# A change to a kernel

A Trainium2 kernel in Tile. Each change is traced through the code before it is run; then its result is given, and at the end why.

## The inputs

From the reference program:

~~~python
D_MODEL = 1024
BATCH = 1
SEQ = 1024
DEPTH = 1
ATT_HEADS = 8
ATT_QK_DIM = 64
ATT_V_DIM = 2 * ATT_QK_DIM
ATT_QK_WIDTH = ATT_HEADS * 2 * ATT_QK_DIM
ATT_WIDTH = ATT_HEADS * ATT_V_DIM
Q_BLOCK = 128
REL_BUCKETS = 32
REL_MAX_DIST = 128
SSM_INNER = 2 * D_MODEL
SSM_HEAD_DIM = 64
SSM_HEADS = SSM_INNER // SSM_HEAD_DIM
SSM_GROUPS = 8
SSM_HEADS_PER_GROUP = SSM_HEADS // SSM_GROUPS
SSM_STATE = 128
SSM_CONV = 4
SSM_CHUNK = 256
SSM_CONV_DIM = SSM_INNER + 2 * SSM_GROUPS * SSM_STATE
N_BRANCH = 2
EPS = 1e-6
SPLITS = (ATT_QK_WIDTH, ATT_QK_WIDTH, ATT_WIDTH, ATT_WIDTH,
          SSM_INNER, SSM_CONV_DIM, SSM_HEADS, N_BRANCH * D_MODEL)
D_IN_PROJ = sum(SPLITS)
SPLIT_IDX = [int(v) for v in np.cumsum(SPLITS)[:-1]]
kernel_name = "hybrid_diffattn_mamba2_gated_parallel"
~~~

The reference program's inputs, by name, type and shape:

~~~text
x: float32 [1, 1024, 1024]
g_pre: float32 [1, 1024]
w_in: float32 [1, 1024, 12320]
att_lambda_q1: float32 [1, 64]
att_lambda_k1: float32 [1, 64]
att_lambda_q2: float32 [1, 64]
att_lambda_k2: float32 [1, 64]
att_subln_g: float32 [1, 128]
rel_bias: float32 [32, 8]
conv_w: float32 [1, 4, 4096]
conv_b: float32 [1, 4096]
dt_bias: float32 [1, 32]
a_log: float32 [1, 32]
d_skip: float32 [1, 32]
ssm_norm_g: float32 [1, 2048]
w_att_proj: float32 [1, 1024, 1024]
w_ssm_proj: float32 [1, 2048, 1024]
w_out: float32 [1, 1024, 1024]
g_post: float32 [1, 1024]
~~~

## The kernel

This version passes the check below. Parts that the changes do not touch are left out, as marked.

~~~python
import math
from contextlib import ExitStack
import numpy as np
import concourse.bass as bass
import concourse.tile as tile
from concourse import mybir
from concourse._compat import with_exitstack
F32 = mybir.dt.float32
F32R = mybir.dt.float32r
I32 = mybir.dt.int32
AF = mybir.ActivationFunctionType
ALU = mybir.AluOpType
AX = mybir.AxisListType
P = 128
D = 1024
S = 1024
NT = S // P
KT = D // P
HEADS = 8
DK = 64
DV = 128
NBUCKET = 32
MAX_DIST = 128
INNER = 2048
SH = 32
SG = 8
HG = 4
PH = 64
NS = 128
CONV = 4
EPS = 1e-6
LAMBDA_INIT = 0.8 - 0.6 * math.exp(-0.3 * 0)
OQ, OK, OV, OG = 0, 1024, 2048, 3072
OZ = 4096
OX = OZ + INNER
OB = OX + INNER
OC = OB + SG * NS
ODT = OC + SG * NS
OM = ODT + SH
NEAR = 384
ORDERED = {getattr(mybir.EngineType, e) for e in ('PE','DVE')}
CI, CU, CM, CE = 0, 128, 256, 384
NCONST = CE + NEAR
def shape_constants():
    c = np.zeros((P, NCONST), np.float32)
    i = np.arange(P)
    c[:, CI:CI + P] = np.eye(P)
    c[:, CU:CU + P] = i[:, None] <= i[None, :]
    c[:, CM:CM + P] = 1.0
    exact = NBUCKET // 2
    for m in range(NEAR):
        d = 255 - m
        if d < 0:
            c[NBUCKET, CE + m] = -1e30
            continue
        b = d
        if d >= exact:
            big = math.log(d / exact) / math.log(MAX_DIST / exact) * (NBUCKET - exact)
            b = min(exact + int(big + 1e-9), NBUCKET - 1)
        c[b, CE + m] += 1.0
        c[NBUCKET - 1, CE + m] -= 1.0
    return c
@with_exitstack
def tile_hybrid_layer(ctx: ExitStack, tc: tile.TileContext, x, g_pre, w_in, lq1, lk1, lq2, lk2,
                      subln_g, rel_bias, conv_w, conv_b, dt_bias, a_log, d_skip, ssm_g,
                      w_att, w_ssm, w_out, g_post, consts, out):
    nc = tc.nc
    x, out = x[0], out[0]
    w_in, w_att, w_ssm, w_out = w_in[0], w_att[0], w_ssm[0], w_out[0]
    conv_w = conv_w[0]
    const = ctx.enter_context(tc.tile_pool(name="const", bufs=1))
    dram = ctx.enter_context(tc.tile_pool(name="dram", bufs=1, space=bass.MemoryType.DRAM))
    small = ctx.enter_context(tc.tile_pool(name="small", bufs=4))
    psp = ctx.enter_context(tc.tile_pool(name="psp", bufs=2, space=bass.MemoryType.PSUM))
    pss = ctx.enter_context(tc.tile_pool(name="pss", bufs=2, space=bass.MemoryType.PSUM))
    pst = ctx.enter_context(tc.tile_pool(name="pst", bufs=2, space=bass.MemoryType.PSUM))
    nc.scalar.preload_act_table_set("exp_and_others")
    def f32(t):
        return t.bitcast(F32)
    def split(h, l, src, eng=None):
        nc.scalar.activation(h, src, AF.Copy)
        (eng or nc.vector).tensor_tensor(l, src, f32(h), op=ALU.subtract)
    def rsqrt(v, n, name):
        y = small.tile([P, n], F32, tag=f"rs_y{n}", name=f"rsy_{name}")
        t = small.tile([P, n], F32, tag=f"rs_t{n}", name=f"rst_{name}")
        nc.vector.tensor_scalar(y.bitcast(I32), v.bitcast(I32), -0.5, 1597463007.0, op0=ALU.mult, op1=ALU.add)
        for _ in range(3):
            nc.vector.tensor_tensor(t, y, y, op=ALU.mult)
            nc.vector.scalar_tensor_tensor(t, t, -0.5, v, op0=ALU.mult, op1=ALU.mult)
            nc.vector.scalar_tensor_tensor(y, t, 1.5, y, op0=ALU.add, op1=ALU.mult)
        return y
    def rms(ss, n, count, eps, name):
        v = small.tile([P, n], F32, tag=f"rs_v{n}", name=f"rsv_{name}")
        nc.vector.tensor_scalar(v, ss, 1.0 / count, eps, op0=ALU.mult, op1=ALU.add)
        return rsqrt(v, n, name)
    hTH = const.tile([P, KT, S], F32R, tag="hTH", name="hTH")
    hTL = const.tile([P, KT, S], F32R, tag="hTL", name="hTL")
    cst = const.tile([P, CE], F32, tag="cst", name="cst")
    ident, tri, ones = cst[:, CI:CI + P], cst[:, CU:CU + P], cst[:, CM:CM + P]
    grow = const.tile([KT + 1, P], F32, tag="grow", name="grow")
    gcol = const.tile([P, KT + 1], F32, tag="gcol", name="gcol")
    subg = const.tile([P, 1], F32, tag="subg", name="subg")
    neg_lam = const.tile([P, 1], F32, tag="neg_lam", name="neg_lam")
    near_d = dram.tile([HEADS, NEAR], F32, name="near_d")
    pe_scope = ExitStack()
    wts_scope = ExitStack()
    wts = wts_scope.enter_context(tc.tile_pool(name="wts", bufs=2))
    posts = []
    now = [0]
    def post(n, fn):
        item = [now[0] + n, fn]
        posts.append(item)
        return item
    def run(item):
        if item in posts:
            posts.remove(item)
            item[1]()
    def tick():
        now[0] += 1
        for item in [i for i in posts if i[0] <= now[0]]:
            run(item)
    def flush():
        while posts:
            run(min(posts, key=lambda i: i[0]))
    def load_cols(w, row0, col0, width, tag, name, off=0, wh=None, wl=None, eng=None, after=2, raws=None):
        if wh is None:
            wh = wts.tile([P, KT, width], F32R, tag=tag + "h", name=name + "h")
            wl = wts.tile([P, KT, width], F32R, tag=tag + "l", name=name + "l")
        for c in range(0, width - off, P):
            n = min(P, width - off - c)
            cols = slice(off + c, off + c + n)
            for i in range(2):
                if raws is None:
                    raw = wts.tile([P, 4, P], F32, tag="raw", bufs=4, name=f"{name}r{off + c}_{i}")
                else:
                    raw = raws(i)
                r0 = row0 + i * 4 * P
                nc.sync.dma_start(raw[:, :, 0:n], w[r0:r0 + 4 * P, col0 + c:col0 + c + n].rearrange("(k p) c -> p k c", p=P))
                post(after + i, lambda raw=raw, i=i, n=n, cols=cols:
                     split(wh[:, i * 4:i * 4 + 4, cols], wl[:, i * 4:i * 4 + 4, cols], raw[:, :, 0:n], eng or nc.gpsimd))
        return wh, wl
    def mm3(ps, terms, first=0, count=None):
        n = 3 * (count or len(terms))
        i = 3 * first
        for (ah, al), (bh, bl) in terms:
            for a, b in ((ah, bh), (ah, bl), (al, bh)):
                nc.tensor.matmul(ps, a, b, start=(i == 0), stop=(i == n - 1))
                i += 1
    def proj_T(w, half, name, rhs=None):
        wh, wl = w
        ps = psp.tile([P, 512], F32, tag="pp", name=name)
        sl = slice(half * 512, half * 512 + 512)
        if rhs is None:
            rhs = [(hTH[:, k, sl], hTL[:, k, sl]) for k in range(KT)]
        else:
            rhs = [(h[:, sl], l[:, sl]) for h, l in rhs]
        terms = [((wh[:, k, :], wl[:, k, :]), rhs[k]) for k in range(KT)]
        mm3(ps, terms[0:4], 0, KT)
        yield
        mm3(ps, terms[4:8], 4, KT)
        return ps
    def proj_N(w, t, n, ps):
        wh, wl = w
        sl = slice(t * P, (t + 1) * P)
        mm3(ps, [((hTH[:, k, sl], hTL[:, k, sl]), (wh[:, k, 0:n], wl[:, k, 0:n])) for k in range(KT)])
    class Stream:
        def __init__(self):
            self.jobs, self.at, self.done, self.owed, self.ahead = [], None, 0, 0.0, 1
        def add(self, load, steps):
            self.jobs.append([load, steps, None, []])
        def load(self, i):
            if i < len(self.jobs) and self.jobs[i][2] is None:
                known = list(posts)
                self.jobs[i][2] = self.jobs[i][0]()
                self.jobs[i][3] = [p for p in posts if p not in known]
        def advance(self):
            if self.at is None:
                for i in range(self.ahead + 1):
                    self.load(self.done + i)
                for item in self.jobs[self.done][3]:
                    run(item)
                self.at = self.jobs[self.done][1](self.jobs[self.done][2])
            try:
                next(self.at)
                tick()
                return True
            except StopIteration:
                self.at = None
                self.done += 1
                return False
        def step(self):
            while self.done < len(self.jobs) and not self.advance():
                pass
        def take(self, n):
            self.owed += n
            while self.owed > 0.5:
                self.step()
                self.owed -= 1.0
        def finish(self, n):
            while self.done < n:
                self.advance()
            self.owed = 0.0
    stream = Stream()
    def parameters(work):
        nc.vector.tensor_scalar(subg, gcol[:, KT:KT + 1], 0.5 * (1.0 - LAMBDA_INIT), None, op0=ALU.mult)
        lam4 = work.tile([P, 4, DK], F32, tag="lam4", name="lam4")
        for i, v in enumerate((lq1, lk1, lq2, lk2)):
            nc.sync.dma_start(lam4[:, i, :], v[0:1, :].broadcast_to([P, DK]))
        lprod = work.tile([P, 2, DK], F32, tag="lprod", name="lprod")
        nc.vector.tensor_tensor(lprod, lam4[:, 0:4:2, :], lam4[:, 1:4:2, :], op=ALU.mult)
        lsum = work.tile([P, 2], F32, tag="lsum", name="lsum")
        nc.vector.tensor_reduce(lsum, lprod, axis=AX.X, op=ALU.add)
        nc.scalar.activation(lsum, lsum, AF.Exp)
        nc.vector.tensor_tensor(neg_lam, lsum[:, 1:2], lsum[:, 0:1], op=ALU.subtract)
        nc.vector.tensor_scalar(neg_lam, neg_lam, -LAMBDA_INIT, None, op0=ALU.add)
        rb = work.tile([NBUCKET + 1, HEADS], F32, tag="rb", name="rb")
        nc.sync.dma_start(rb[0:NBUCKET, :], rel_bias)
        nc.vector.memset(rb[NBUCKET:NBUCKET + 1, :], 1.0)
        onehot = work.tile([NBUCKET + 1, NEAR], F32, name="onehot")
        nc.sync.dma_start(onehot, consts[0:NBUCKET + 1, CE:])
        pb = pst.tile([P, 512], F32, tag="t", name="pb")
        nc.tensor.matmul(pb[0:HEADS, 0:NEAR], rb, onehot, start=True, stop=True)
        near_s = work.tile([HEADS, NEAR], F32, tag="near_s", name="near_s")
        nc.scalar.activation(near_s, pb[0:HEADS, 0:NEAR], AF.Copy)
        nc.scalar.dma_start(near_d, near_s)
    pe_scope.enter_context(tc.manual_schedule(engines=ORDERED))
    heads_scope = ExitStack()
    heads = heads_scope.enter_context(tc.tile_pool(name="heads", bufs=2))
    lo, hi = slice(0, 64), slice(64, 128)
    skew_d = dram.tile([HEADS, P, NEAR], F32, name="skew_d")
    o_d = dram.tile([HEADS, P, S], F32, name="o_d")
    y_d = dram.tile([2 * SG, P, S], F32, name="y_d")
    sig_d = dram.tile([2 * KT, P, S], F32, name="sig_d")
    mix_d = dram.tile([KT, P, S], F32, name="mix_d")
    class Head:
        def __init__(self, h):
            self.h = h
            for tag in ("qs", "kh", "kl"):
                setattr(self, tag, heads.tile([P, 2, S], F32R, tag=tag, name=f"{tag}{h}"))
            self.vv = heads.tile([P, NT, 2 * DV], F32R, tag="vv", name=f"vv{h}")
            self.gg = heads.tile([P, NT, DV], F32, tag="gg", name=f"gg{h}")
        def load_near(self):
            self.near = heads.tile([P, 256], F32, tag="near", name=f"near{self.h}")
            nc.sync.dma_start(skew_d[self.h], near_d[self.h:self.h + 1, :].broadcast_to([P, NEAR]))
            nc.sync.dma_start(self.near, bass.AP(skew_d.tensor, skew_d.offset + self.h * P * NEAR + 127, [[NEAR - 1, P], [1, 256]]))
        def keys(self, w, half):
            kh, kl = self.kh, self.kl
            sl = slice(half * 512, half * 512 + 512)
            ps = yield from proj_T(w, half, f"pk{self.h}_{half}")
            nc.scalar.activation(kh[lo, 0, sl], ps[lo], AF.Copy)
            nc.scalar.activation(kh[hi, 1, sl], ps[hi], AF.Copy)
            def low():
                nc.vector.tensor_tensor(kl[lo, 0, sl], ps[lo], f32(kh[lo, 0, sl]), op=ALU.subtract)
                nc.vector.tensor_tensor(kl[hi, 1, sl], ps[hi], f32(kh[hi, 1, sl]), op=ALU.subtract)
                for part in (kh, kl):
                    nc.sync.dma_start(f32(part[hi, 0, sl]), f32(part[lo, 0, sl]))
                    nc.sync.dma_start(f32(part[lo, 1, sl]), f32(part[hi, 1, sl]))
            post(1, low)
            yield
        def queries(self, w, half):
            qs = self.qs
            sl = slice(half * 512, half * 512 + 512)
            ps = yield from proj_T(w, half, f"pq{self.h}_{half}")
            nc.scalar.activation(qs[lo, 0, sl], ps[lo], AF.Copy, scale=DK ** -0.5)
            nc.scalar.activation(qs[hi, 1, sl], ps[hi], AF.Copy, scale=DK ** -0.5)
            def low():
                nc.vector.scalar_tensor_tensor(qs[hi, 0, sl], ps[lo], DK ** -0.5, f32(qs[lo, 0, sl]), op0=ALU.mult, op1=ALU.subtract)
                nc.vector.scalar_tensor_tensor(qs[lo, 1, sl], ps[hi], DK ** -0.5, f32(qs[hi, 1, sl]), op0=ALU.mult, op1=ALU.subtract)
            post(1, low)
            yield
        def values(self, w):
            vv, gg = self.vv, self.gg
            for t in range(0, NT, 2):
                ps = psp.tile([P, 512], F32, tag="pp", name=f"pv{self.h}_{t}")
                proj_N(w, t, 256, ps[:, 0:256])
                yield
                proj_N(w, t + 1, 256, ps[:, 256:512])
                both = ps.rearrange("p (t c) -> p t c", t=2)
                two = slice(t, t + 2)
                nc.scalar.activation(vv[:, two, 0:DV], both[:, :, 0:DV], AF.Copy)
                nc.scalar.activation(gg[:, two, :], both[:, :, DV:], AF.Tanh, scale=0.5)
                def low(both=both, two=two):
                    nc.vector.tensor_tensor(vv[:, two, DV:], both[:, :, 0:DV], f32(vv[:, two, 0:DV]), op=ALU.subtract)
                    nc.vector.scalar_tensor_tensor(gg[:, two, :], gg[:, two, :], 1.0, both[:, :, DV:], op0=ALU.add, op1=ALU.mult)
                post(1, low)
                yield
    def load_values(h):
        wh = wts.tile([P, KT, 288], F32R, tag="wbh", bufs=1, name=f"wvh{h}")
        wl = wts.tile([P, KT, 288], F32R, tag="wbl", bufs=1, name=f"wvl{h}")
        load_cols(w_in, 0, OV + h * P, P, "", f"wv{h}", wh=wh, wl=wl)
        load_cols(w_in, 0, OG + h * P, 2 * P, "", f"wg{h}", off=P, wh=wh, wl=wl)
        return wh, wl
    def both_halves(steps):
        def run(w):
            for half in range(2):
                yield from steps(w, half)
        return run
    def load_wa(w, row0, col0, name, after=2):
        return lambda: load_cols(w, row0, col0, P, "wa", name, after=after)
    made_heads = {}
    def add_head(h):
        stream.add(load_wa(w_in, 0, OK + h * P, f"wk{h}"), lambda w: both_halves(made_heads[h].keys)(w))
        stream.add(load_wa(w_in, 0, OQ + h * P, f"wq{h}"), lambda w: both_halves(made_heads[h].queries)(w))
        stream.add(lambda: load_values(h), lambda w: made_heads[h].values(w))
    def add_gate(d):
        def steps(w, half):
            pg = yield from proj_T(w, half, f"pg{d}_{half}")
            th = wts.tile([P, 512], F32, tag="gt", name=f"gt{d}_{half}")
            nc.scalar.activation(th, pg, AF.Tanh, scale=0.5)
            nc.scalar.dma_start(sig_d[d, :, half * 512:half * 512 + 512], th)
            yield
        stream.add(load_wa(w_in, 0, OM + d * P, f"wm{d}"), both_halves(steps))
    def load_z(g):
        wh = wts.tile([P, KT, 288], F32R, tag="wbh", bufs=1, name=f"wzh{g}")
        wl = wts.tile([P, KT, 288], F32R, tag="wbl", bufs=1, name=f"wzl{g}")
        load_cols(w_in, 0, OZ + g * 256, 256, "", f"wz{g}", wh=wh, wl=wl)
        if g == 0:
            raws = [work.tile([P, 4, SH], F32, tag="rawd", name=f"wdtr{i}") for i in range(2)]
            load_cols(w_in, 0, ODT, 256 + SH, "", f"wdt{g}", off=256, wh=wh, wl=wl, eng=nc.vector, raws=lambda i: raws[i])
        return wh, wl
    gate_next = iter(range(2 * KT))
    spare = [heads.tile([P, S], F32, tag=tag, name=f"xs_{tag}") for tag in ("qs", "kh")]
    head = Head(0)
    with tc.tile_pool(name="norm", bufs=1, reuse_waits="tile") as work:
        def load_x(half):
            tiles = []
            for t in range(half * 4, half * 4 + 4):
                xt = spare[t - 6] if t >= 6 else work.tile([P, D], F32, tag="xt", bufs=6, name=f"xt{t}")
                nc.sync.dma_start(xt, x[t * P:(t + 1) * P, :])
                tiles.append(xt)
            return tiles
        nc.scalar.dma_start(cst, consts[:, 0:CE])
        nc.scalar.dma_start(grow[0:KT, :], g_pre[0].rearrange("(k p) -> k p", p=P))
        nc.scalar.dma_start(grow[KT:, :], subln_g)
        xs = load_x(0)
        pg = pst.tile([P, 512], F32, tag="t", name="pgcol")
        nc.tensor.transpose(pg[:, 0:KT + 1], grow, ident[0:KT + 1, 0:KT + 1])
        nc.vector.tensor_copy(gcol, pg[:, 0:KT + 1])
        xs += load_x(1)
        first = [load_cols(w_in, 0, OK, P, "wa", "wk0"), load_cols(w_in, 0, OQ, P, "wa", "wq0")]
        sums = [small.tile([P, 4], F32, tag="ss4", name=f"ssx{half}") for half in range(2)]
        def squared(t):
            sq = work.tile([P, D], F32, tag="sq", bufs=1, name=f"sqx{t}")
            nc.scalar.activation(sq, xs[t], AF.Square, accum_out=sums[t // 4][:, t % 4:t % 4 + 1])
        def scaled(half):
            r = rms(sums[half], 4, D, EPS, f"x{half}")
            for j in range(4):
                xt = xs[half * 4 + j]
                nc.vector.tensor_scalar(xt, xt, r[:, j:j + 1], None, op0=ALU.mult)
        def put(half, k, pt):
            sl = slice(half * 512, half * 512 + 512)
            nc.scalar.activation(hTH[:, k, sl], pt, AF.Copy, scale=gcol[:, k:k + 1])
            nc.vector.scalar_tensor_tensor(hTL[:, k, sl], pt, gcol[:, k:k + 1], f32(hTH[:, k, sl]),
                                           op0=ALU.mult, op1=ALU.subtract)
        def turned(half, ks):
            pts = []
            if len(ks) == 2 and ks[0] % 4 == 2:
                both = pss.tile([P, 2, 512], F32, tag="s", name=f"ptx{half}_{ks[0]}")
                pts = [both[:, 0], both[:, 1]]
            else:
                pts = [pst.tile([P, 512], F32, tag="t", name=f"ptx{half}_{k}") for k in ks]
            for k, pt in zip(ks, pts):
                for j in range(4):
                    nc.tensor.transpose(pt[:, j * P:(j + 1) * P], xs[half * 4 + j][:, k * P:(k + 1) * P], ident)
            for k, pt in zip(ks, pts):
                put(half, k, pt)
        for t in range(NT):
            squared(t)
            if t == 3:
                scaled(0)
        turned(0, (0, 1))
        tick()
        tick()
        turned(0, (2, 3))
        tick()
        turned(0, (4, 5))
        turned(0, (6, 7))
        scaled(1)
        stream.add(lambda: load_values(0), head.values)
        for h in range(1, HEADS):
            add_head(h)
            add_gate(next(gate_next))
        for _ in range(7):
            add_gate(next(gate_next))
        for half in range(2):
            for make, w in ((head.keys, first[0]), (head.queries, first[1])):
                for i, _ in enumerate(make(w, half)):
                    if half == 0 and make == head.keys and i == 0:
                        stream.load(0)
                    tick()
            if half == 0:
                for ks in ((0, 1), (2, 3), (4, 5), (6, 7)):
                    stream.step()
                    turned(1, ks)
                parameters(work)
        stream.finish(1)
        head.load_near()
        flush()
    later = []
    def due():
        for item in list(later):
            item[0] -= 1
            if item[0] <= 0:
                later.remove(item)
                item[1]()
    class Block:
        def __init__(self, head, qb, ss):
            self.head, self.qb, self.ss = head, qb, ss
            self.nm = f"{head.h}_{qb}"
        def scores(self):
            head, qb, nm = self.head, self.qb, self.nm
            n = (qb + 1) * P
            qsl = slice(qb * P, (qb + 1) * P)
            parts, negs = [], []
            for l0 in range(0, n, 512):
                width = min(512, n - l0)
                wide = max(width, 256)
                s = pss.tile([P, 2, 512], F32, tag="s", name=f"s{nm}_{l0}")
                for m in range(2):
                    nc.tensor.matmul(s[:, m, 0:wide], head.qs[:, m, qsl], head.kh[:, m, l0:l0 + wide], start=True, stop=False)
                    nc.tensor.matmul(s[:, m, 0:wide], head.qs[:, m, qsl], head.kl[:, m, l0:l0 + wide], start=False, stop=True)
                a = max(n - 256, l0, 0)
                b = l0 + width
                if a < b:
                    j = 256 - (n - a)
                    nc.vector.tensor_tensor(s[:, :, a - l0:b - l0], s[:, :, a - l0:b - l0],
                                            head.near[:, None, j:j + b - a].broadcast_to([P, 2, b - a]), op=ALU.add)
                ng = small.tile([P, 2], F32, tag="ng", name=f"ng{nm}_{l0}")
                nc.vector.tensor_reduce(ng, s[:, :, 0:width], axis=AX.X, op=ALU.max, negate=True)
                parts.append((s, l0, width))
                negs.append(ng)
            neg = negs[0]
            if len(negs) == 2:
                neg = small.tile([P, 2], F32, tag="ng2", name=f"ngm{nm}")
                nc.vector.tensor_tensor(neg, negs[0], negs[1], op=ALU.min)
            self.p = [work.tile([P, 2, 512], F32, tag="p", bufs=4, name=f"p{nm}_{l0}") for _, l0, _ in parts]
            self.parts, self.neg = parts, neg
        def exponentials(self):
            self.sums = small.tile([P, 2, 2], F32, tag="sums", name=f"sums{self.nm}")
            for i, (s, l0, width) in enumerate(self.parts):
                for m in range(2):
                    nc.scalar.activation(self.p[i][:, m, 0:width], s[:, m, 0:width], AF.Exp, bias=self.neg[:, m:m + 1],
                                         accum_out=self.sums[:, i, m:m + 1])
        def combined(self):
            sums, nm = self.sums, self.nm
            den = sums[:, 0, :]
            if len(self.parts) == 2:
                nc.vector.tensor_tensor(den, den, sums[:, 1, :], op=ALU.add)
            self.rec = small.tile([P, 2], F32, tag="rec", bufs=8, name=f"rec{nm}")
            nc.vector.reciprocal(self.rec, den)
            nlam = small.tile([P, 1], F32, tag="nlam", name=f"nlam{nm}")
            nc.vector.scalar_tensor_tensor(nlam, self.rec[:, 1:2], den[:, 0:1], neg_lam, op0=ALU.mult, op1=ALU.mult)
            for i, (_, _, width) in enumerate(self.parts):
                p = self.p[i][:, :, 0:width]
                nc.vector.scalar_tensor_tensor(p[:, 0], p[:, 1], nlam, p[:, 0], op0=ALU.mult, op1=ALU.add)
        def weights(self):
            self.w = []
            for i, k0 in enumerate(range(0, self.qb + 1, 4)):
                m = min(4, self.qb + 1 - k0)
                ah = work.tile([P, 4, P], F32R, tag="ah", bufs=3, name=f"ah{self.nm}_{k0}")
                al = work.tile([P, 4, P], F32R, tag="al", bufs=3, name=f"al{self.nm}_{k0}")
                pt = pst.tile([P, 512], F32, tag="t", name=f"pta{self.nm}_{k0}")
                for j in range(m):
                    nc.tensor.transpose(pt[:, j * P:(j + 1) * P], self.p[i][:, 0, j * P:(j + 1) * P], ident)
                split(ah[:, 0:m, :], al[:, 0:m, :], pt[:, 0:m * P].rearrange("p (a b) -> p a b", b=P))
                self.w += [(ah[:, j, :], al[:, j, :]) for j in range(m)]
        def output(self):
            nm, qb, vv, rec = self.nm, self.qb, self.head.vv, self.rec[:, 0:1]
            po = pst.tile([P, 512], F32, tag="t", name=f"po{nm}")
            for k, (ah, al) in enumerate(self.w):
                nc.tensor.matmul(po[:, 0:256], ah, vv[:, k, :], start=(k == 0), stop=False)
                nc.tensor.matmul(po[:, 0:256], al, vv[:, k, :], start=False, stop=(k == qb))
            self.o = work.tile([P, DV], F32, tag="o", bufs=8, name=f"o{nm}")
            sq = work.tile([P, DV], F32, tag="sqo", bufs=1, name=f"sq{nm}")
            nc.vector.tensor_reduce(self.o, po[:, 0:2 * DV].rearrange("p (t c) -> p c t", t=2), axis=AX.X, op=ALU.add)
            nc.scalar.activation(sq, self.o, AF.Square, scale=rec, accum_out=self.ss)
    def normed(head, part, blocks, ss):
        h = head.h
        r = rms(ss, 4, DV, EPS, f"o{h}_{part}")
        for j, b in enumerate(blocks):
            nc.vector.tensor_tensor(r[:, j:j + 1], r[:, j:j + 1], b.rec[:, 0:1], op=ALU.mult)
        for j, b in enumerate(blocks):
            nc.vector.scalar_tensor_tensor(b.o, b.o, r[:, j:j + 1], head.gg[:, part * 4 + j, :], op0=ALU.mult, op1=ALU.mult)
        def transposed():
            pt = pst.tile([P, 512], F32, tag="t", name=f"pto{h}_{part}")
            for j, b in enumerate(blocks):
                nc.tensor.transpose(pt[:, j * P:(j + 1) * P], b.o, ident)
            oT = work.tile([P, 512], F32, tag="oT", bufs=1, name=f"oT{h}_{part}")
            nc.scalar.activation(oT, pt, AF.Copy, scale=subg)
            nc.scalar.dma_start(o_d[h, :, part * 512:part * 512 + 512], oT)
        later.append([2, transposed])
    with tc.tile_pool(name="attn", bufs=2, reuse_waits="tile") as work:
        before = None
        softmax = [1.0 + 0.3 * qb + 0.4 * (qb >= 4) for qb in range(NT)]
        for h in range(HEADS):
            if h + 1 < HEADS:
                following = made_heads[h + 1] = Head(h + 1)
            else:
                following = None
            steps = 20
            unit = 0.52 * steps / sum(softmax)
            for part in range(2):
                ss = small.tile([P, 4], F32, tag="ss4", name=f"sso{h}_{part}")
                blocks = [Block(head, part * 4 + j, ss[:, j:j + 1]) for j in range(4)]
                for j, block in enumerate(blocks):
                    due()
                    if before:
# ... lines 508 to 515 left out
                    if block.qb >= 4:
                        block.exponentials()
                    if before and j == 0:
                        normed(*ended)
                    stream.take(unit * softmax[block.qb] * 0.6)
                    block.combined()
                    stream.take(unit * softmax[block.qb] * 0.4)
                    before = block
                ended = (head, part, blocks, ss)
            if following:
                following.load_near()
                stream.finish(1 + 4 * (h + 1))
                head = following
        stream.finish(1 + 4 * 7 + 5)
        before.weights()
        stream.take(2)
# ... lines 532 to 538 left out
    with tc.tile_pool(name="bra", bufs=2, reuse_waits="tile") as work:
        rhs = []
        for i in range(HEADS):
            th = work.tile([P, S], F32R, tag="rh", bufs=HEADS, name=f"oTh{i}")
            tl = work.tile([P, S], F32R, tag="rl", bufs=HEADS, name=f"oTl{i}")
            nc.sync.dma_start(f32(tl), o_d[i])
            rhs.append((th, tl))
        gate_jobs = len(stream.jobs)
        def att_steps(d):
            def steps(w, half):
                sl = slice(half * 512, half * 512 + 512)
                th = w[2][half]
                py = yield from proj_T(w[0:2], half, f"pya{d}_{half}", rhs)
                nc.vector.scalar_tensor_tensor(th, th, 1.0, py, op0=ALU.add, op1=ALU.mult)
                nc.sync.dma_start(mix_d[d, :, sl], th)
                yield
            return both_halves(steps)
        def att_load(d):
            def load():
                ths = [work.tile([P, 512], F32, tag="th", bufs=6, name=f"tha{d}_{half}") for half in range(2)]
                for half, th in enumerate(ths):
                    nc.sync.dma_start(th, sig_d[d, :, half * 512:half * 512 + 512])
                return *load_cols(w_att, 0, d * P, P, "wa", f"wpa{d}"), ths
            return load
# ... lines 563 to 576 left out
    scon = ssm_scope.enter_context(tc.tile_pool(name="scon", bufs=1, reuse_waits="tile"))
    dtb = scon.tile([P, SH], F32, tag="dtb", name="dtb")
    nc.sync.dma_start(dtb, dt_bias[0:1, :].broadcast_to([P, SH]))
    aneg = scon.tile([P, SH], F32, tag="aneg", name="aneg")
# ... lines 581 to 583 left out
    dsk = scon.tile([P, SH], F32, tag="dsk", name="dsk")
    nc.sync.dma_start(dsk, d_skip[0:1, :].broadcast_to([P, SH]))
    NCT = (INNER + 2 * SG * NS) // P
    cw = scon.tile([P, CONV * NCT], F32, tag="cw", name="cw")
    cg = scon.tile([P, NCT + 2 * SG], F32, tag="cg", name="cg")
    rows = scon.tile([P, 2, P], F32, tag="rows", name="rows")
# ... lines 590 to 592 left out
    def parameter_columns():
        pw = pst.tile([P, 512], F32, tag="t", name="pw")
        nc.tensor.transpose(pw[:, 0:P], rows[:, 0, :], ident)
        nc.tensor.transpose(pw[:, P:P + NCT + 2 * SG], rows[0:NCT + 2 * SG, 1, :], ident[0:NCT + 2 * SG, 0:NCT + 2 * SG])
        nc.vector.tensor_scalar(cw, pw[:, 0:P], 0.5, None, op0=ALU.mult)
        nc.vector.tensor_scalar(cg[:, 0:NCT], pw[:, P:P + NCT], 0.5, None, op0=ALU.mult)
        nc.vector.tensor_copy(cg[:, NCT:], pw[:, P + NCT:P + NCT + 2 * SG])
    cw3 = cw.rearrange("p (j n) -> p j n", j=CONV)
    cb, gss = cg[:, 0:NCT], cg[:, NCT:]
    dtr = scon.tile([P, NT, SH], F32, tag="dtr", name="dtr")
    dts = scon.tile([P, NT, SH], F32, tag="dts", name="dts")
    acs = scon.tile([P, NT, SH], F32, tag="acs", name="acs")
    eacs = scon.tile([P, NT, SH], F32, tag="eacs", name="eacs")
    elast = scon.tile([P, NT, SH], F32, tag="elast", name="elast")
    dend = scon.tile([P, NT, SH], F32, tag="dend", name="dend")
    arow_d = dram.tile([SH, S], F32, name="arow_d")
    def steps_and_decays():
        n = NT * SH
        flat = lambda t: t.rearrange("p a b -> p (a b)")
        e, z, q = (work.tile([P, n], F32, tag="v", bufs=9, name=f"sp_{i}") for i in "ezq")
# ... lines 613 to 625 left out
        adt = work.tile([P, NT, SH], F32, tag="v", bufs=9, name="adt")
        nc.vector.tensor_tensor(adt, dts, aneg[:, None, :].broadcast_to([P, NT, SH]), op=ALU.mult)
        yield
        pa = pst.tile([P, 512], F32, tag="t", name="pacs")
        nc.tensor.matmul(pa[:, 0:n], tri, flat(adt), start=True, stop=True)
        nc.vector.tensor_copy(flat(acs), pa[:, 0:n])
        pl = pst.tile([P, 512], F32, tag="t", name="plast")
# ... lines 633 to 639 left out
        pr = pss.tile([P, 2, 512], F32, tag="s", name="parow")
        for c in range(NT):
            nc.tensor.transpose(pr[0:SH, c // 4, (c % 4) * P:(c % 4 + 1) * P], acs[:, c, :], ident)
        ar = work.tile([SH, S], F32, tag="sz", name="ar_s")
# ... lines 644 to 646 left out
    class Group:
        def __init__(self, g):
            self.g = g
            self.xT = work.tile([P, 2, S], F32, tag="xT", name=f"xT{g}")
            self.bT = work.tile([P, S], F32, tag="bT", name=f"bT{g}")
            self.cT = work.tile([P, S], F32, tag="cT", name=f"cT{g}")
            self.sz = None
        def convolutions(self):
            g = self.g
            return ((self.bT, 16 + g, "b"), (self.cT, 24 + g, "c"), (self.xT[:, 0, :], 2 * g, "x0"), (self.xT[:, 1, :], 2 * g + 1, "x1"))
        def gate(self, w):
            g = self.g
            self.sz = work.tile([P, NT, 256], F32, tag="sz", name=f"sz{g}")
            count = 1 if g == 0 else 2
            for t in range(0, NT, count):
                ps = psp.tile([P, 512], F32, tag="pp", name=f"pz{g}_{t}")
# ... lines 663 to 677 left out
        def conv_silu(self, ct, dst, name):
            def run(w):
                before = None
                for half in range(2):
                    ps = yield from proj_T(w, half, f"pu{name}_{half}")
                    out_h = dst[:, half * 512:half * 512 + 512]
                    u = work.tile([P, CONV - 1 + 512], F32, tag="u", bufs=3, name=f"u{name}_{half}")
# ... lines 685 to 690 left out
                    def taps(u=u, out_h=out_h):
                        for j in range(CONV - 1):
                            nc.vector.scalar_tensor_tensor(out_h, u[:, j:j + 512], cw3[:, j, ct:ct + 1], out_h, op0=ALU.mult, op1=ALU.add)
                    def gated(u=u, out_h=out_h):
                        nc.vector.scalar_tensor_tensor(out_h, u[:, 0:512], 1.0, out_h, op0=ALU.add, op1=ALU.mult)
# ... lines 696 to 701 left out
    def add_group(g):
        for i, col in enumerate((OB + g * NS, OC + g * NS, OX + g * 256, OX + g * 256 + P)):
            def steps(w, i=i):
                dst, ct, nm = groups[g].convolutions()[i]
                return groups[g].conv_silu(ct, dst, f"{nm}{g}")(w)
            stream.add(load_wa(w_in, 0, col, f"wu{i}_{g}"), steps)
        if g:
            stream.add(lambda: load_z(g), lambda w: groups[g].gate(w))
    def b4(ap):
        return ap[:, :, None].broadcast_to([P, HG, PH])
    def v4(ap):
        return ap.rearrange("p (a b) -> p a b", a=HG)
    class Chunk:
        def __init__(self, group, c, ss):
            self.group, self.c, self.ss = group, c, ss
            self.nm = f"{group.g}_{c}"
            self.tok = slice(c * P, (c + 1) * P)
            self.hs = slice(group.g * HG, (group.g + 1) * HG)
        def decays(self):
            g, c, mt = self.group, self.c, self.mt
            for i in range(HG):
                nc.scalar.activation(mt[:, i, :], mt[:, i, :], AF.Relu, scale=-1.0, bias=acs[:, c, g.g * HG + i:g.g * HG + i + 1])
            nc.scalar.activation(mt, mt, AF.Exp, scale=-1.0)
        def load(self):
            self.mt = work.tile([P, HG, P], F32, tag="mt", bufs=4, name=f"mt{self.nm}")
            nc.scalar.dma_start(self.mt, bass.AP(arow_d.tensor, arow_d.offset + self.group.g * HG * S + self.c * P,
                                               [[0, P], [S, HG], [1, P]]))
        def prepare(self):
            g, c, nm, tok, hs, mt = self.group, self.c, self.nm, self.tok, self.hs, self.mt
            more = c < NT - 1
            px = pst.tile([P, 512], F32, tag="t", name=f"px{nm}")
# ... lines 733 to 737 left out
            self.xb = work.tile([P, 512], F32, tag="xb", bufs=3, name=f"xb{nm}")
# ... lines 739 to 744 left out
            self.xdt = work.tile([P, 256], F32, tag="xdt", bufs=3, name=f"xdt{nm}")
            self.v = work.tile([P, 256], F32, tag="v", bufs=9, name=f"v{nm}")
            if more:
                self.xe = work.tile([P, 256], F32, tag="xe", bufs=3, name=f"xe{nm}")
            cbm = work.tile([P, P], F32, tag="cbm", name=f"cbm{nm}")
            def rest():
                nc.gpsimd.tensor_tensor(v4(self.v), xs, b4(dsk[:, hs]), op=ALU.mult)
                nc.vector.tensor_tensor(cbm, self.xb[:, 384:512], tri, op=ALU.mult)
                nc.vector.tensor_tensor(mt, mt, cbm[:, None, :].broadcast_to([P, HG, P]), op=ALU.mult)
                nc.vector.tensor_tensor(v4(self.xdt), xs, b4(dts[:, c, hs]), op=ALU.mult)
                if more:
                    nc.vector.tensor_tensor(v4(self.xe), xs, b4(dend[:, c, hs]), op=ALU.mult)
            self.rest = post(1, rest)
        def advance(self, state):
            run(self.rest)
            g, c, nm, tok, hs, mt, v = self.group, self.c, self.nm, self.tok, self.hs, self.mt, self.v
            pd = pss.tile([P, 2, 512], F32, tag="s", name=f"pd{nm}")
# ... lines 762 to 769 left out
            if c < NT - 1:
                new = work.tile([P, 256], F32, tag="state", name=f"st{nm}")
# ... lines 772 to 777 left out
            if c > 0:
                yo = work.tile([P, 256], F32, tag="yo", name=f"yo{nm}")
# ... lines 780 to 782 left out
            def squared():
                sq = work.tile([P, 256], F32, tag="sqy", bufs=1, name=f"sqy{nm}")
                nc.scalar.activation(sq, v, AF.Square, accum_out=self.ss)
            self.squared = post(1, squared)
            return new
    def finish(g, part, chunks, ss):
        for ch in chunks:
            run(ch.squared)
        r = rms(ss, 4, 256, 4.0 * EPS, f"y{g}_{part}")
        for j, ch in enumerate(chunks):
            nc.vector.tensor_scalar(ch.v, ch.v, r[:, j:j + 1], None, op0=ALU.mult)
        def transposed(i):
            pt = pst.tile([P, 512], F32, tag="t", name=f"pty{g}_{part}_{i}")
            for j, ch in enumerate(chunks):
                nc.tensor.transpose(pt[:, j * P:(j + 1) * P], ch.v[:, i * P:(i + 1) * P], ident)
            yT = work.tile([P, 512], F32, tag="yT", bufs=1, name=f"yT{g}_{part}_{i}")
            ct = 2 * g + i
            nc.scalar.activation(yT, pt, AF.Copy, scale=gss[:, ct:ct + 1])
            nc.scalar.dma_start(y_d[ct, :, part * 512:part * 512 + 512], yT)
        later.append([2, lambda: transposed(0)])
        later.append([3, lambda: transposed(1)])
    with tc.tile_pool(name="ssm", bufs=2, reuse_waits="tile") as work:
# ... lines 805 to 824 left out
        def load_early():
            slots = [("xT", 2), ("bT", 1), ("cT", 1), ("sz", 2), ("first", 2)]
            i = 0
            for tag, count in slots:
                t = work.tile([P, count, 2, 512], F32R, tag=tag, bufs=1 if tag == "first" else None, name=f"early_{tag}")
                for j in range(count):
                    th, tl = t[:, j, 0], t[:, j, 1]
                    nc.sync.dma_start(f32(tl), y_d[i, :, 0:512])
                    post(3, lambda i=i, th=th, tl=tl: split(th, tl, f32(tl), nc.gpsimd if i % 2 else nc.vector))
                    early.append((th, tl))
                    i += 1
        def add_early(d):
            def steps(w):
                wh, wl = w
                th = wts.tile([P, 512], F32, tag="gt", name=f"the{d}")
                nc.sync.dma_start(th, sig_d[KT + d, :, 0:512])
                mx = work.tile([P, CONV - 1 + 512], F32, tag="u", bufs=3, name=f"mxe{d}")[:, 0:512]
                nc.sync.dma_start(mx, mix_d[d, :, 0:512])
                py = psp.tile([P, 512], F32, tag="pp", name=f"pye{d}")
# ... lines 844 to 855 left out
        def load_wo(d):
            while wo_items:
                run(wo_items.pop(0))
            if not wo:
                wo.extend([const.tile([P, KT, D], F32R, tag="hTH", name="woH"), const.tile([P, KT, D], F32R, tag="hTL", name="woL")])
            for c in range(0, D, 512):
                raw = wts.tile([P, 512], F32, tag="raw", bufs=4, name=f"wor{d}_{c}")
                nc.sync.dma_start(raw, w_out[d * P:(d + 1) * P, c:c + 512])
                wo_items.append(post(1, lambda raw=raw, d=d, c=c:
                     split(wo[0][:, d, c:c + 512], wo[1][:, d, c:c + 512], raw, nc.gpsimd if c else nc.vector)))
# ... lines 866 to 871 left out
        def chunk(i):
            if i not in made:
                g, c = chunks[i]
                if c % 4 == 0:
                    squares[g, c // 4] = small.tile([P, 4], F32, tag="ss4", name=f"ssy{g}_{c // 4}")
                made[i] = Chunk(groups[g], c, squares[g, c // 4][:, c % 4:c % 4 + 1])
            return made[i]
# ... lines 879 to 927 left out
    with tc.tile_pool(name="fin", bufs=2, reuse_waits="tile") as work:
        woH, woL = wo
        rhs, mixes = {}, {}
        def load_rhs(half, tiles, after=2):
            items = []
            sl = slice(half * 512, half * 512 + 512)
            for i in tiles:
                th = work.tile([P, 512], F32R, tag="rh", bufs=2 * SG, name=f"yT{half}_h{i}")
                tl = work.tile([P, 512], F32R, tag="rl", bufs=2 * SG, name=f"yT{half}_l{i}")
                (nc.scalar if half == 0 and i % 2 else nc.sync).dma_start(f32(tl), y_d[i, :, sl])
                items.append(post(after, lambda i=i, th=th, tl=tl: split(th, tl, f32(tl), nc.gpsimd if i % 2 else nc.vector)))
                rhs[half, i] = th, tl
            return items
        def new_mix(half):
            mixes[half] = [(wts.tile([P, 4, 512], F32R, tag="wbh", bufs=1, name=f"mixH0_{half}"),
                            wts.tile([P, 4, 512], F32R, tag="wbl", bufs=1, name=f"mixL0_{half}")),
                           (work.tile([P, 4, 512], F32R, tag="mixH1", bufs=1, name=f"mixH1_{half}"),
                            work.tile([P, 4, 512], F32R, tag="mixL1", bufs=1, name=f"mixL1_{half}"))]
        def load_tail(row0, d, name):
            wh = work.tile([P, KT, P], F32R, tag="wth", name=name + "h")
            wl = work.tile([P, KT, P], F32R, tag="wtl", name=name + "l")
            return load_cols(w_ssm, row0, d * P, P, "", name, wh=wh, wl=wl, eng=nc.vector)
        def sum_steps(half, d, ws, tiles):
            sl = slice(half * 512, half * 512 + 512)
            nm = f"{half}_{d}"
            th = wts.tile([P, 512], F32, tag="gt", name=f"th{nm}")
            nc.sync.dma_start(th, sig_d[KT + d, :, sl])
            mx = work.tile([P, 512], F32, tag="mx", name=f"mx{nm}")
            nc.sync.dma_start(mx, mix_d[d, :, sl])
            py = psp.tile([P, 512], F32, tag="pp", name=f"pys{nm}")
# ... lines 958 to 962 left out
            def gated():
                nc.vector.scalar_tensor_tensor(th, th, 1.0, py, op0=ALU.add, op1=ALU.mult)
                nc.vector.tensor_tensor(th, th, mx, op=ALU.add)
                mh, ml = mixes[half][d // 4]
                nc.scalar.activation(mh[:, d % 4, :], th, AF.Copy, scale=0.5)
                nc.vector.scalar_tensor_tensor(ml[:, d % 4, :], th, 0.5, f32(mh[:, d % 4, :]), op0=ALU.mult, op1=ALU.subtract)
            post(1, gated)
            yield
        def add_first(ds):
            def load():
                ws = [load_tail(D, d, f"wp1_0_{d}") for d in ds[-1:]]
                return [load_cols(w_ssm, D, d * P, P, "wa", f"wp1_0_{d}") for d in ds[:-1]] + ws
            def steps(ws):
                for d, w in zip(ds, ws):
                    yield from sum_steps(0, d, [w], range(KT, 2 * KT))
            stream.add(load, steps)
        def add_second(d):
            stream.add(lambda: (load_cols(w_ssm, 0, d * P, P, "wa", f"wp0_1_{d}"), load_tail(D, d, f"wp1_1_{d}")),
                       lambda ws: sum_steps(1, d, ws, range(2 * KT)))
        def out_block(half, j):
# ... lines 983 to 985 left out
            ys = [work.tile([P, 512], F32, tag="ys", bufs=2, name=f"yo{t}_{c}") for c in range(2)]
            ss = small.tile([P, 2], F32, tag="ss2", name=f"sse{t}")
            for c in range(2):
                cs = slice(c * 512, c * 512 + 512)
                ps = psp.tile([P, 512], F32, tag="pp", name=f"pout{t}_{c}")
# ... lines 991 to 993 left out
                sq = work.tile([P, 512], F32, tag="mx", name=f"sqe{t}_{c}")
# ... lines 995 to 997 left out
            s1 = small.tile([P, 1], F32, tag="ss1", name=f"ss1e{t}")
            nc.vector.tensor_tensor(s1, ss[:, 0:1], ss[:, 1:2], op=ALU.add)
            r = rms(s1, 1, D, EPS, f"e{t}")
            for c in range(2):
                cs = slice(c * 512, c * 512 + 512)
                xt = wts.tile([P, 512], F32, tag="gt", name=f"xr{t}_{c}")
# ... lines 1004 to 1006 left out
        gpost = work.tile([P, D], F32, tag="gpost", bufs=1, name="gpost")
# ... lines 1008 to 1032 left out
_INS = ["x", "g_pre", "w_in", "att_lambda_q1", "att_lambda_k1", "att_lambda_q2", "att_lambda_k2", "att_subln_g",
        "rel_bias", "conv_w", "conv_b", "dt_bias", "a_log", "d_skip", "ssm_norm_g", "w_att_proj", "w_ssm_proj",
        "w_out", "g_post"]
def kernel(**inputs):
# ... lines 1037 to 1042 left out
    for name, a in given.items():
        arrays[f"in_{name}"] = a
        args.append(nc.dram_tensor(f"in_{name}", a.shape, mybir.dt.from_np(a.dtype), kind="ExternalInput").ap())
    out = nc.dram_tensor("out_0", (1, S, D), F32, kind="ExternalOutput").ap()
# ... lines 1047 to 1051 left out
~~~

## The check

Each version is built for the chip and then run in the instruction-level simulator with its race detector on. The run must end, and the outputs must be finite and agree with the reference within bounds. A version can fail by a data race, a semaphore race, a deadlock, NaN or inf, wrong values, a read of memory that it has not written, or a refusal by the build. The simulator fills memory that was never written with NaN and refuses most reads of bytes that still belong to an earlier tile. Tile gives a tile its slot at its first write; tiles of one tag take their slots in the order in which the code first writes them, while other ready work may be reordered; a deadlock over slots is found when the kernel is built.

## Change 1, to the kernel above

~~~diff
--- before.py
+++ after.py
@@ -38,7 +38,7 @@
 ODT = OC + SG * NS
 OM = ODT + SH
 NEAR = 384
-ORDERED = {getattr(mybir.EngineType, e) for e in ('PE','DVE')}
+ORDERED = {mybir.EngineType.PE}
 CI, CU, CM, CE = 0, 128, 256, 384
 NCONST = CE + NEAR
 def shape_constants():
@@ -97,8 +97,6 @@
     hTL = const.tile([P, KT, S], F32R, tag="hTL", name="hTL")
     cst = const.tile([P, CE], F32, tag="cst", name="cst")
     ident, tri, ones = cst[:, CI:CI + P], cst[:, CU:CU + P], cst[:, CM:CM + P]
-    grow = const.tile([KT + 1, P], F32, tag="grow", name="grow")
-    gcol = const.tile([P, KT + 1], F32, tag="gcol", name="gcol")
     subg = const.tile([P, 1], F32, tag="subg", name="subg")
     neg_lam = const.tile([P, 1], F32, tag="neg_lam", name="neg_lam")
     near_d = dram.tile([HEADS, NEAR], F32, name="near_d")
@@ -202,7 +200,7 @@
             self.owed = 0.0
     stream = Stream()
     def parameters(work):
-        nc.vector.tensor_scalar(subg, gcol[:, KT:KT + 1], 0.5 * (1.0 - LAMBDA_INIT), None, op0=ALU.mult)
+        nc.vector.tensor_scalar(subg, subg, 0.5 * (1.0 - LAMBDA_INIT), None, op0=ALU.mult)
         lam4 = work.tile([P, 4, DK], F32, tag="lam4", name="lam4")
         for i, v in enumerate((lq1, lk1, lq2, lk2)):
             nc.sync.dma_start(lam4[:, i, :], v[0:1, :].broadcast_to([P, DK]))
@@ -319,81 +317,65 @@
             load_cols(w_in, 0, ODT, 256 + SH, "", f"wdt{g}", off=256, wh=wh, wl=wl, eng=nc.vector, raws=lambda i: raws[i])
         return wh, wl
     gate_next = iter(range(2 * KT))
-    spare = [heads.tile([P, S], F32, tag=tag, name=f"xs_{tag}") for tag in ("qs", "kh")]
+    spare = [heads.tile([P, S], F32, tag=tag, name=f"xs_{tag}") for tag in ("qs", "kh", "kl")]
     head = Head(0)
     with tc.tile_pool(name="norm", bufs=1, reuse_waits="tile") as work:
-        def load_x(half):
-            tiles = []
-            for t in range(half * 4, half * 4 + 4):
-                xt = spare[t - 6] if t >= 6 else work.tile([P, D], F32, tag="xt", bufs=6, name=f"xt{t}")
-                nc.sync.dma_start(xt, x[t * P:(t + 1) * P, :])
-                tiles.append(xt)
-            return tiles
+        xs = [spare[t - 5] if t >= 5 else work.tile([P, D], F32, tag="xt", bufs=5, name=f"xt{t}") for t in range(NT)]
+        def load_x(t):
+            nc.sync.dma_start(xs[t], x[t * P:(t + 1) * P, :])
+        gpre = work.tile([P, D], F32, tag="gpre", name="gpre")
         nc.scalar.dma_start(cst, consts[:, 0:CE])
-        nc.scalar.dma_start(grow[0:KT, :], g_pre[0].rearrange("(k p) -> k p", p=P))
-        nc.scalar.dma_start(grow[KT:, :], subln_g)
-        xs = load_x(0)
-        pg = pst.tile([P, 512], F32, tag="t", name="pgcol")
-        nc.tensor.transpose(pg[:, 0:KT + 1], grow, ident[0:KT + 1, 0:KT + 1])
-        nc.vector.tensor_copy(gcol, pg[:, 0:KT + 1])
-        xs += load_x(1)
-        first = [load_cols(w_in, 0, OK, P, "wa", "wk0"), load_cols(w_in, 0, OQ, P, "wa", "wq0")]
-        sums = [small.tile([P, 4], F32, tag="ss4", name=f"ssx{half}") for half in range(2)]
-        def squared(t):
-            sq = work.tile([P, D], F32, tag="sq", bufs=1, name=f"sqx{t}")
-            nc.scalar.activation(sq, xs[t], AF.Square, accum_out=sums[t // 4][:, t % 4:t % 4 + 1])
-        def scaled(half):
-            r = rms(sums[half], 4, D, EPS, f"x{half}")
-            for j in range(4):
-                xt = xs[half * 4 + j]
-                nc.vector.tensor_scalar(xt, xt, r[:, j:j + 1], None, op0=ALU.mult)
-        def put(half, k, pt):
-            sl = slice(half * 512, half * 512 + 512)
-            nc.scalar.activation(hTH[:, k, sl], pt, AF.Copy, scale=gcol[:, k:k + 1])
-            nc.vector.scalar_tensor_tensor(hTL[:, k, sl], pt, gcol[:, k:k + 1], f32(hTH[:, k, sl]),
-                                           op0=ALU.mult, op1=ALU.subtract)
-        def turned(half, ks):
-            pts = []
-            if len(ks) == 2 and ks[0] % 4 == 2:
-                both = pss.tile([P, 2, 512], F32, tag="s", name=f"ptx{half}_{ks[0]}")
-                pts = [both[:, 0], both[:, 1]]
-            else:
-                pts = [pst.tile([P, 512], F32, tag="t", name=f"ptx{half}_{k}") for k in ks]
-            for k, pt in zip(ks, pts):
-                for j in range(4):
-                    nc.tensor.transpose(pt[:, j * P:(j + 1) * P], xs[half * 4 + j][:, k * P:(k + 1) * P], ident)
-            for k, pt in zip(ks, pts):
-                put(half, k, pt)
-        for t in range(NT):
-            squared(t)
-            if t == 3:
-                scaled(0)
-        turned(0, (0, 1))
-        tick()
-        tick()
-        turned(0, (2, 3))
-        tick()
-        turned(0, (4, 5))
-        turned(0, (6, 7))
-        scaled(1)
+        nc.scalar.dma_start(gpre, g_pre[0:1, :].broadcast_to([P, D]))
+        nc.scalar.dma_start(subg, subln_g[0].rearrange("(p c) -> p c", c=1))
+        load_x(0)
+        load_x(1)
         stream.add(lambda: load_values(0), head.values)
         for h in range(1, HEADS):
             add_head(h)
             add_gate(next(gate_next))
         for _ in range(7):
             add_gate(next(gate_next))
+        stream.load(0)
+        for t in range(2, NT):
+            load_x(t)
+        def scaled(t):
+            ss = small.tile([P, 2], F32, tag="ss2", name=f"ssx{t}")
+            for j in range(2):
+                sq = work.tile([P, D], F32, tag="sq", bufs=1, name=f"sqx{t + j}")
+                nc.scalar.activation(sq, xs[t + j], AF.Square, accum_out=ss[:, j:j + 1])
+            r = rms(ss, 2, D, EPS, f"x{t}")
+            for j in range(2):
+                nc.vector.scalar_tensor_tensor(xs[t + j], xs[t + j], r[:, j:j + 1], gpre, op0=ALU.mult, op1=ALU.mult)
+        def turned(t):
+            both = pss.tile([P, 2, 4, P], F32, tag="s", name=f"ptx{t}")
+            tok = slice(t * P, (t + 1) * P)
+            for k in range(KT):
+                nc.tensor.transpose(both[:, k // 4, k % 4], xs[t][:, k * P:(k + 1) * P], ident)
+            for i in range(2):
+                split(hTH[:, 4 * i:4 * i + 4, tok], hTL[:, 4 * i:4 * i + 4, tok], both[:, i])
+        scaled(0)
+        tick()
+        tick()
+        tick()
+        turned(0)
+        turned(1)
+        for t in range(2, NT, 2):
+            scaled(t)
+            stream.step()
+            turned(t)
+            stream.step()
+            turned(t + 1)
+            if t == 2:
+                first = [load_cols(w_in, 0, OK, P, "wa", "wk0")]
+            if t == 4:
+                first.append(load_cols(w_in, 0, OQ, P, "wa", "wq0"))
+                parameters(work)
+        stream.finish(1)
         for half in range(2):
             for make, w in ((head.keys, first[0]), (head.queries, first[1])):
-                for i, _ in enumerate(make(w, half)):
-                    if half == 0 and make == head.keys and i == 0:
-                        stream.load(0)
+                for _ in make(w, half):
                     tick()
-            if half == 0:
-                for ks in ((0, 1), (2, 3), (4, 5), (6, 7)):
-                    stream.step()
-                    turned(1, ks)
-                parameters(work)
-        stream.finish(1)
+        stream.load(1)
         head.load_near()
         flush()
     later = []
~~~

### Trace

1. The hunks, in order.
- `ORDERED` loses DVE; only PE stays under `tc.manual_schedule`.
- `grow` and `gcol` leave pool `const`.
- `parameters` scales `subg` in place.
- `spare` gains a third tile (tag `kl`); tag `xt` goes from 6 to 5 slots; new tile `gpre` [128,1024] F32; new DMAs into `gpre` and `subg`.
- `stream.load(0)` moves ahead of the x loads 2..7 (tags `wbh`, `wbl`, `raw`).
- New `scaled(t)` (tags `ss2`, `sq`, `rs_*2`) and `turned(t)` (PSUM tag `s`, writes `hTH`/`hTL`).
- The six `stream.step()` calls now begin before the `wk0`/`wq0` loads (tags `wah`, `wal`, pool `wts`, bufs=2); `stream.finish(1)` comes before `keys`/`queries`; `stream.load(1)` is added.

2. DVE out of `ORDERED`. Can reordered vector work race? Each new vector instruction works on pool tiles or `const` tiles, and Tile draws read and write dependences per tile, so `rsqrt`'s chain on `y`, `t`, `v` remains a chain. What goes is only the fixed issue order on DVE, and dropping it cannot close a cycle.

3. `subg`. Written by `nc.scalar.dma_start(subg, subln_g[0].rearrange("(p c) -> p c", c=1))`: 128 values (ATT_V_DIM = 128) onto [128,1], F32 to F32, no cast, so the ACT queue is legal. `parameters(work)` is called once, at `t == 4`, so the factor is applied once, after the DMA. The first reader is `scale=subg` in `normed`. No printed use of `gcol` or `grow` remains after the diff.

4. x tiles. `xs[0..4]` take the five `xt` slots; `xs[5..7]` are `spare[0..2]`, 4 KiB each inside 8 KiB slots of `qs`, `kh`, `kl` (pool `heads`, bufs=2). `load_x(5..7)` write them first; `Head(0)` takes the second slot of each tag at `keys`/`queries`. `Head(1)` reuses the spare slots, released after `turned(5..7)`. All eight tiles are loaded before `scaled(2)`; `scaled(0)` needs only tiles 0 and 1, loaded by `load_x(0)`, `load_x(1)`. Pool `norm` loses 4 KiB of `xt` and gains 4 KiB of `gpre`, so its size is unchanged.

5. `scaled` and `turned`. With tokens on partitions, `(x * r) * gpre` multiplies along the feature axis, and `gpre` holds `g_pre` broadcast over partitions; this equals the old per-partition `gcol` scale after the transpose. All SBUF inputs start at partition 0. `both` is [128,2,4,128] F32, 4 KiB per partition, two banks, the size of the other `s` tiles. Transpose k lands in bank k//4 at columns (k%4)*128; `split` copies `both[:, i]` [128,4,128] into `hTH[:, 4i:4i+4, tok]`. It has one PSUM input on DVE (default `eng`), the other being `f32(h)` in SBUF. Indices match for k = 0..7.

6. Does `values` read `hTH` columns before they are written? Each step runs to the next `yield`. At t=2: step 1 is `proj_N` of token tile 0, step 2 tile 1, both turned already. At t=4: tiles 2, 3, after `turned(2)`, `turned(3)`. At t=6: tiles 4, 5. `stream.finish(1)` does 6, 7 after `turned(7)`. The weight splits from `stream.load(0)` are posted at now 0 for ticks 2 and 3, and the three `tick()` calls trace them before step 1. Every read has its writer traced earlier.

7. Which tiles take tag `wah`, in which order? `Stream.__init__` sets `self.ahead` to 1, and neither the diff nor the printed `norm` block changes it. `advance` runs `for i in range(self.ahead + 1): self.load(self.done + i)` when `self.at is None`. So the first `stream.step()` (t=2, done=0, now=3) loads job 0, already loaded, and job 1. Job 1 is the first job of `add_head(1)`: `load_wa(w_in, 0, OK + h * P, f"wk{h}")`, tiles `wk1h`/`wk1l`. Its splits are posted for ticks 5 and 6. The ticks:
- t=2: step 1 gives now=4; step 2 gives now=5, and the split of `wk1` i=0 is traced, the first write of tag `wah`. Then `wk0` is loaded, posts at 7 and 8.
- t=4: now=6 (`wk1` i=1), now=7 (`wk0` i=0, second tile of the tag). Then `wq0` is loaded, posts at 9 and 10.
- t=6: now=8 (`wk0` i=1), now=9 (`wq0` i=0, third tile of the tag).
The later `stream.load(1)` finds `self.jobs[1][2]` set and does nothing. First-write order is `wk1h`, `wk0h`, `wq0h`, and likewise for `wal`.

8. Can `wq0h` get a slot? `wh = wts.tile([P, KT, width], F32R, tag=tag + "h", ...)` has no `bufs` override and `wts` has `bufs=2`. `wk1h` and `wk0h` hold both slots. In the earlier version the order was `wk0`, `wq0`, `wk1`, so the third tile was one that nothing read until both of the others were finished. Now the loop `for half in range(2): for make, w in ((head.keys, first[0]), (head.queries, first[1]))` traces the PE work as keys half 0 (`wk0`), queries half 0 (`wq0`), keys half 1 (`wk0`), queries half 1 (`wq0`).
- `wk0h` is released only after the matmuls into `pk0_1`.
- `wk1h` is released only after the matmuls into `pk1_0` and `pk1_1`, traced in the attention loop through `stream.take`.
- Both groups come after the matmuls into `pq0_0`, which read `wq0h`.
PE is still in `ORDERED`, and the Trainium skill page "TensorE: Matmul & The Clock Gate" states that matmuls start and end in program order. Independently, `pq0_0`, `pk0_1` and `pk1_0` all have tag `pp` and are first written in code order. The split into `wq0h` needs a slot, the slot needs `pk0_1` or head 1's keys, and those stand behind `pq0_0`, which needs the split. The cycle holds on every schedule.

9. Remaining places. Tag `raw` (4 slots): the four value loads are consumed at ticks 2 and 3, then `wk1` and `wk0` use two each and are consumed; `wq0`'s two stay held only because of step 8. `pb` in `parameters` takes tag `t`, with the removed `pgcol` and `ptx` tiles no longer competing. Tag `s` alternates two slots over eight `turned` calls, each released by its two splits. The rest of the attention loop and later phases are partly left out and untouched by the diff.

10. Weighing. Steps 2 to 6 and 9 close: shapes, writers and values of the new normalisation are consistent, and space does not grow. Step 8 finds three live tiles on the two-slot tags `wah`/`wal`, with both possible releases behind the reader of the third. A slot deadlock is found when the kernel is built, ahead of anything the simulator could report. The forecast is a deadlock at the split into `wq0h`.

Verdict before the run: it deadlocks (chance of passing: 4 in 100).

### Result

The version deadlocked.

~~~text
DeadlockException: Deadlock detected!
Tile wq0h_403 (needed by I-519, InstActivation from kernel.py::81) is waiting for a slot of tag 'wah' of pool 'wts' (bufs=2); all of that tag's slots are held by wk0h_293, wk1h_206.
Tile wv1r0_0_872 (needed by I-873, InstDMACopy from kernel.py::136) is waiting for a slot of tag 'raw' of pool 'wts' (bufs=4); all of that tag's slots are held by wq0r0_0_405, wq0r0_1_407, wq1r0_0_742, wq1r0_1_744.
Tile near2_2472 (needed by I-2474, InstDMACopy from kernel.py::243) is waiting for a slot of tag 'near' of pool 'heads' (bufs=2); all of that tag's slots are held by near0_715, near1_1561.
If the tiles on a line above must be live at the same time, raise bufs= for their tag or give some of them another tag.
  line 1029, in kernel: with tile.TileContext(nc) as tc:
~~~

## Trying a fix

Steps 7 and 8 found this fault: the message's `wq0h_403` waits on tag `wah` (bufs=2), held by `wk0h_293` and `wk1h_206`. Its `raw` and `near` lines follow from that stall. A repair must keep job 1 from loading before `wk0` and `wq0`.

~~~diff
--- before.py
+++ after.py
@@ -337,4 +337,5 @@
             add_gate(next(gate_next))
         stream.load(0)
+        stream.ahead = 0
         for t in range(2, NT):
             load_x(t)
@@ -376,4 +377,5 @@
                 for _ in make(w, half):
                     tick()
+        stream.ahead = 1
         stream.load(1)
         head.load_near()
~~~

With `ahead` at 0 the early steps load only job 0, so `wah` and `wal` take `wk0`, `wq0`, `wk1`. The third tile waits for `pk0_1`, whose inputs need neither it nor its successors. `wq0`'s last split falls at tick 10, inside `stream.finish(1)`, before the keys. Restoring 1 keeps the later prefetch. No tile is added. A fault in the attention loop, hidden so far by the failed build, remains the main risk. Chance of passing: 85 in 100.

The patched version passed the check.

The patched version passed the check; it was not run on a chip. The pass bears out that the slot order was the fault. Clearing the tags' cycle is a cure; it gives up loading `wk1` beside the early `stream.step()` calls. "A repair must keep job 1 from loading" first is false: tracing both halves of `head.keys` before `head.queries` would release `wk0h` ahead of `pq0_0`, though this was not run. Neither hunk was tested alone.

## Why change 1 failed

The deciding rule is Tile's slot allocation, which the message states; the write order comes from the code. With two slots, the third tile of a tag waits for the last reader of an earlier one, so that reader must not stand behind the third tile's own first reader on PE.

In the original kernel `wk0` and `wq0` were split before the first `stream.step()`, so `wk1h` came third and waited only for head 0. In the failing version the build stops while the instructions are being ordered, so no program exists and nothing reaches a chip.

The trace in hindsight. Steps 7 and 8 decided it: the tick count (5, 7, 9) gave the first-write order, and the message bore it out. Step 8's placing of head 1's keys used `stream.take` in a loop with left-out lines, but the printed calls suffice. Step 9 counted `wq0`'s two `raw` slots; the message adds `wq1`'s two. The patched version's pass, with the same `scaled`, `turned`, `subg` and `ORDERED` lines, supports steps 2 to 6 in the simulator.

To carry over. When a change alters the order in which the tiles of a tag are first written, as by moving the first call of a prefetching stream ahead of hand-placed loads, list the first writes of that tag in traced order. Check for each tile beyond `bufs` that one of the tiles then holding the slots can reach its last use without waiting for anything that needs the new tile.
